# A change to a kernel

A Trainium2 kernel in raw Bass. Each change is traced through the code before it is run; then its result is given, and at the end why.

## The inputs

From the reference program:

~~~python
D_MODEL = 1024
BATCH = 1
SEQ = 256
DEPTH = 2
MEM_LEN = 256
A_HEADS = 4
A_HEAD_DIM = 64
A_WIDTH = A_HEADS * A_HEAD_DIM
CHUNK = 128
MLA_HEADS = 8
MLA_NOPE = 64
MLA_ROPE = 32
MLA_V = 64
Q_LORA = 256
KV_LORA = 128
MLA_WIDTH = MLA_HEADS * MLA_V
Q_BLOCK = 128
ROPE_BASE = 10000.0
C_WIDTH = 256
CONV_W = 3
D_WIDTH = 256
POOL_WINDOWS = (2, 4, 8, 16)
D_GROUP = D_WIDTH // len(POOL_WINDOWS)
MIX_WIDTH = A_WIDTH + MLA_WIDTH + C_WIDTH + D_WIDTH
P_A = 2 * A_WIDTH
P_B = Q_LORA + KV_LORA + MLA_ROPE
P_C = 3 * C_WIDTH
P_D = D_WIDTH
P_IN = P_A + P_B + P_C + P_D
X_HEADS = 4
X_HEAD_DIM = D_MODEL // X_HEADS
N_EXPERTS = 16
N_GROUPS = 4
EXPERTS_PER_GROUP = N_EXPERTS // N_GROUPS
TOP_K = 2
D_FF_EXPERT = 256
ALPHA = (2 * DEPTH) ** 0.25
BETA = (8 * DEPTH) ** -0.25
EPS = 1e-6
kernel_name = "hybrid_headgroup_deepnorm_moe_trunk"
~~~

The reference program's inputs, by name, type and shape:

~~~text
x: float32 [1, 256, 1024]
mem: float32 [1, 256, 1024]
positions: int32 [1, 256]
w_in: float32 [2, 1024, 1952]
gmlp_v_norm_g: float32 [2, 256]
gmlp_w_s: float32 [2, 4, 128, 128]
gmlp_b_s: float32 [2, 4, 128]
mla_q_norm_g: float32 [2, 256]
mla_w_uq: float32 [2, 256, 768]
mla_kv_norm_g: float32 [2, 128]
mla_w_ukv: float32 [2, 128, 1024]
conv_w: float32 [2, 3, 256]
pool_w: float32 [2, 4, 64, 64]
pool_scale: float32 [2, 256]
w_out: float32 [2, 1280, 1024]
ln1_g: float32 [2, 1024]
ln1_b: float32 [2, 1024]
xattn_wq: float32 [2, 1024, 1024]
xattn_wk: float32 [2, 1024, 1024]
xattn_wv: float32 [2, 1024, 1024]
xattn_wo: float32 [2, 1024, 1024]
ln2_g: float32 [2, 1024]
ln2_b: float32 [2, 1024]
router_w: float32 [1024, 16]
router_b: float32 [16]
moe_w_gate: float32 [2, 16, 1024, 256]
moe_w_up: float32 [2, 16, 1024, 256]
moe_w_down: float32 [2, 16, 256, 1024]
ln3_g: float32 [2, 1024]
ln3_b: float32 [2, 1024]
~~~

## The kernel

This version passes the check below. Parts that the changes do not touch are left out, as marked.

~~~python
from contextlib import ExitStack
import numpy as np
import concourse.bass as bass
from concourse import mybir
F32 = mybir.dt.float32
F32R = mybir.dt.float32r
BF16 = mybir.dt.bfloat16
I32 = mybir.dt.int32
ALU = mybir.AluOpType
ACT = mybir.ActivationFunctionType
AX_X = mybir.AxisListType.X
P = 128
# ... lines 13 to 19 left out
X_HEADS = 4
N_GROUPS, PER_GROUP = 4, 4
# ... lines 22 to 32 left out
RAW_SLOTS = 6
# ... lines 34 to 45 left out
def ring_jobs():
    jobs = [(f"xa{i}", "dve") for i in range(4)]
    jobs += [("cq", "act"), ("ckv", "dve"), ("v", "act"), ("ssq", "dve"), ("ssk", "dve"), ("u", "act"),
             ("rb0", "dve"), ("b", "act")]
    jobs += [("qn0", "act"), ("qn1", "act"), ("qr", "dve"), ("qrs", "dve"), ("kn0", "act"), ("kn1", "act"),
             ("vv0", "act"), ("vv1", "act")]
    jobs += [("s0", "act"), ("s1", "act"), ("c", "act"), ("s2", "act"), ("s3", "act"), ("wst", "act"), ("h", "act"),
             ("pt0", "act"), ("pt1", "act"), ("s4", "act"), ("s5", "act"), ("d", "act")]
    jobs += [(f"mt{i}", "dve") for i in range(4)]
    jobs += [("pv0", "dve"), ("xk0", "act"), ("mix", "dve"), ("pt2", "act"), ("pt3", "act"), ("s6", "act"),
             ("s7", "act"), ("xk1", "act"), ("pv1", "dve"), ("pt4", "act"), ("pt5", "act"), ("xk2", "act"),
             ("yd", "dve"), ("pv2", "dve"), ("pt6", "act"), ("pt7", "act"), ("pv3", "dve"), ("xk3", "act")]
# ... lines 58 to 65 stand in the diff
    return jobs
def hybrid_trunk_kernel(nc, x, mem, positions, w_in, gmlp_v_norm_g, gmlp_w_s, gmlp_b_s, mla_q_norm_g,
                        mla_w_uq, mla_kv_norm_g, mla_w_ukv, conv_w, pool_w, pool_scale, w_out, ln1_g,
                        ln1_b, xattn_wq, xattn_wk, xattn_wv, xattn_wo, ln2_g, ln2_b, router_w, router_b,
                        moe_w_gate, moe_w_up, moe_w_down, ln3_g, ln3_b, rope_freq, rope_sign, pool_inv, pair_order, out):
    _, SEQ, D = x.shape
    DEPTH = w_in.shape[0]
    E = router_w.shape[1]
    T = SEQ // P
    DC = D // P
    MIX = w_out.shape[1]
    YC = MIX // P
    FF = moe_w_gate.shape[3]
    QL = mla_w_uq.shape[1]
    ALPHA = float((2 * DEPTH) ** 0.25)
    assert T == 2 and DC == 8 and YC == 10 and FF == 256 and E == 16 and QL == 256
# ... lines 82 to 84 left out
    while MISC % 4:
        raise AssertionError(f"{MISC} ring jobs: the banks must come round with the layer")
# ... lines 87 to 94 left out
        by = JOBS[i][1]
# ... lines 96 to 99 left out
    def used(u, l):
        return l * UNITS + (u + 1 + SPLIT_SLOTS)
    def split(u, l):
        return l * UNITS + (u + 1 + RAW_SLOTS)
    with ExitStack() as ctx:
        def sb(name, shape, dt=F32):
            return ctx.enter_context(nc.sbuf_tensor(name, shape, dt))
        def sem(name):
            return ctx.enter_context(nc.semaphore(name))
# ... lines 109 to 111 left out
        X = sb("X", [P, T, D])
        x_hi = sb("x_hi", [P, DC, SEQ], F32R)
        x_lo = sb("x_lo", [P, DC, SEQ], F32R)
        mem_kT = sb("mem_kT", [P, T * D])
        y_hi = sb("y_hi", [P, YC, SEQ], F32R)
# ... lines 117 to 130 left out
        ident = sb("ident", [P, P])
# ... lines 132 to 134 left out
        order = sb("order", [P, 2, PER_GROUP, PER_GROUP])
        pinv = sb("pinv", [P, 2, PAD + 1])
        rw = sb("rw", [P, 3 * P], F32R)
        rw_hi, rw_lo = (rw[:, i * P:(i + 1) * P].rearrange("p (c e) -> p c e", c=DC) for i in range(2))
# ... lines 139 to 151 left out
        before = sb("before", [P, P])
        slots = sb("slots", [P, P], BF16)
        place = sb("place", [P, T, N_GROUPS])
# ... lines 155 to 190 left out
        kT = mem_kT[:].rearrange("p (c n) -> p c n", c=DC)
        xv = at(2048, T, D)
        qT = at(4096, DC, SEQ)
# ... lines 194 to 200 left out
        precede = at(4352, 8, PER_GROUP * PER_GROUP)
        precede2 = at(4480, 8, PER_GROUP * PER_GROUP)
        w_third = [rounded("w_third_hi", 6000, 2048), rounded("w_third_lo", 8048, 2048)]
        xn_hi = rounded("xn_hi", 0, T, DC, P)
        xn_lo = rounded("xn_lo", 2048, T, DC, P)
        s_t = at(4096, 2, FF)
        s_th = wsT[:].rearrange("p a b -> p (a b)").rearrange("p (a b) -> p a b", a=2)
        to_token = rounded("to_token", 4608, N_GROUPS, SEQ)
        ang = at(2048, 4, SEQ)
        pos_i = at(3072, SEQ)
        rwraw = at(3328, DC, E)
        ring = ctx.enter_context(nc.psum_tensor("ring", [P, 4, 512], F32))
        quad = ctx.enter_context(nc.psum_tensor("quad", [P, 4, 512], F32))
        def bank(name):
# ... lines 215 to 220 stand in the diff
        hi_done = sem("hi_done")
        split_done = sem("split_done")
        unit_used = sem("unit_used")
        misc_ready = sem("misc_ready")
        act_emptied = sem("act_emptied")
        dve_emptied = sem("dve_emptied")
        quad_free = sem("quad_free")
        quad_v = sem("quad_v")
        ident_ready = sem("ident_ready")
        sp_passed = sem("sp_passed")
        pe_passed = sem("pe_passed")
        act_passed = sem("act_passed")
        xhi_done = sem("xhi_done")
        start_full = sem("start_full")
        pre_full = sem("pre_full")
        const_full = sem("const_full")
        small_full = sem("small_full")
        ln_full = sem("ln_full")
        ln_read = sem("ln_read")
        ln_var = sem("ln_var")
        ln_rstd = sem("ln_rstd")
        x_ready = sem("x_ready")
        ws_masked = sem("ws_masked")
# ... lines 244 to 268 left out
        slots_ready = sem("slots_ready")
        gathered = sem("gathered")
        gath_hi = sem("gath_hi")
        gath_lo = sem("gath_lo")
        slot_gated = sem("slot_gated")
        to_token_done = sem("to_token_done")
# ... lines 275 to 280 stand in the diff
        moe_tanh = sem("moe_tanh")
        h_ready = sem("h_ready")
        rope_arg = sem("rope_arg")
        rope_sined = sem("rope_sined")
        rwhi = sem("rwhi")
# ... lines 286 to 288 left out
        def gate_unit(k):
            return U_MOE + (2 * k if k < 2 else 3 * k - 2)
        def up_unit(k):
            return U_MOE + (1 if k == 0 else 3 * k)
        def down_unit(k):
            return U_MOE + 3 * k + 5 if k < E - 2 else UNITS - E + k
# ... lines 295 to 302 left out
        KV_PIECES = ((slice(0, 160), slice(0, 160)), (slice(160, 176), slice(144, 160)), (slice(176, 192), slice(128, 144)))
        def kv_views(dst):
            return (dst[:, 1 % SPLIT_SLOTS, 0:DC * KV_COLS].rearrange("p (k n) -> p k n", k=DC),
                    raw[:, 1 % RAW_SLOTS, 0:DC * 160].rearrange("p (k n) -> p k n", k=DC))
        @block.sync
        def _(sp):
            def load(u, l, src, shape, i=0):
                sp.wait_ge(split_done, split(u, l) - RAW_SLOTS + i)
                sp.sem_inc(sp_passed, 1)
                n = int(np.prod(shape))
                dst = raw[:, u % RAW_SLOTS, 0:n].rearrange("p (a b) -> p a b", a=shape[0])
                sp.dma_start(dst, src).then_inc(raw_full[u % RAW_SLOTS], 16)
            def by_columns(w, c0, n):
                return w[:, c0:c0 + n].rearrange("(p c) n -> p c n", c=DC)
            def expert(l, e, what, u, i):
                if what == "d":
                    load(u, l, moe_w_down[l, e].rearrange("(c p) n -> p c n", p=P), (2, D), i)
                else:
                    w = moe_w_gate if what == "g" else moe_w_up
                    load(u, l, w[l, e].rearrange("(p c) n -> p c n", c=DC), (DC, FF), i)
            with nc.allow_non_contiguous_dma(reason="small vectors, one element a partition"):
                sp.dma_start(pos_i.bitcast(I32), positions[0].partition_broadcast(P)).then_inc(pre_full, 16)
                sp.dma_start(freq[:, 0:1], rope_freq.rearrange("(p a) -> p a", a=1)).then_inc(pre_full, 16)
                sp.dma_start(freq[:, 1:2], rope_sign.rearrange("(p a) -> p a", a=1)).then_inc(pre_full, 16)
            for t in range(T):
                sp.dma_start(X[:, t, :], x[0, t * P:(t + 1) * P, :]).then_inc(start_full, 16)
            sp.dma_start(rwraw, router_w.rearrange("(p c) e -> p c e", c=DC)).then_inc(pre_full, 16)
            with sp.Fori(0, DEPTH) as l:
                first = {"u": 0, "v": 256, "cq": 512, "ckv": 768, "b": 928, "c": 1184, "h": 1440, "d": 1696}
                for u, name in enumerate(IN_UNITS):
                    n = 160 if name == "ckv" else 256
                    load(u, l, by_columns(w_in[l], first[name], n), (DC, n))
                for i in range(K_EARLY):
                    load(K_UNITS[i], l, by_columns(xattn_wk[l], 256 * i, 256), (DC, 256))
                for i, (c0, n) in enumerate(OUT_CHUNKS):
                    src = w_out[l, c0 * P:(c0 + n) * P, :].rearrange("(c p) n -> p c n", p=P)
                    load(U_OUT + i, l, src, (n, D))
                for i in range(K_EARLY, 4):
                    load(K_UNITS[i], l, by_columns(xattn_wk[l], 256 * i, 256), (DC, 256))
                for i in range(4):
                    load(U_V + i, l, xattn_wv[l].rearrange("(p c) n -> p c n", c=DC)[:, 2 * i:2 * i + 2, :], (2, D))
                for i in range(4):
                    load(U_Q + i, l, by_columns(xattn_wq[l], 256 * i, 256), (DC, 256))
# ... lines 346 to 348 left out
                for k in range(2):
                    expert(l, k, "g", gate_unit(k), 0)
                    expert(l, k, "u", up_unit(k), 0)
                with sp.Fori(0, STEPS) as i:
                    for k in (2, 3):
                        expert(l, i * 2 + k, "g", gate_unit(k), i * 6)
                        expert(l, i * 2 + (k - 2), "d", down_unit(k - 2), i * 6)
                        expert(l, i * 2 + k, "u", up_unit(k), i * 6)
                for k in (E - 2, E - 1):
                    expert(l, k, "d", down_unit(k), 0)
            for t in range(T):
                sp.wait_ge(x_ready, T + 3 * T * DEPTH - T + t + 1)
                sp.dma_start(out[0, t * P:(t + 1) * P, :], X[:, t, :]).then_inc(stored, 16)
            sp.wait_ge(stored, 16 * T)
        SMALL_LAYER = 16 * 17
        @block.gpsimd
        def _(pool):
            nc.gpsimd.memset(ident[:], 0.0)
# ... lines 367 to 371 left out
            nc.gpsimd.affine_select(out=ident[:], in_=ident[:], compare_op=ALU.not_equal, fill=1.0, base=0,
# ... lines 373 to 377 left out
            nc.gpsimd.iota(slots[:], pattern=[[1, P]], base=0, channel_multiplier=0,
# ... lines 379 to 404 left out
            for l in range(DEPTH):
# ... lines 406 to 429 left out
                for t in range(T):
                    nc.gpsimd.tensor_tensor(xn_lo[:, t], X[:, t, :].rearrange("p (q c) -> p c q", c=DC),
# ... lines 432 to 438 left out
        def _(act):
            def hi(u, l, n, i=0):
# ... lines 441 to 444 left out
                act.wait_ge(unit_used, used(slot_before(u), l) + (i * 6 if not isinstance(i, int) else 0))
                for a in range(2):
                    s = slice(a * n // 2, (a + 1) * n // 2)
                    nc.scalar.copy(unit_slot(u, 0, n)[:, s], raw[:, u % RAW_SLOTS, s]).then_inc(hi_done, 1)
            def hi_rotary(l):
                act.wait_ge(raw_full[1], l * (UNITS // RAW_SLOTS * 16) + 16)
                act.wait_ge(unit_used, used(1 - SPLIT_SLOTS, l))
                h, r = kv_views(w_hi)
                for d, sl in KV_PIECES:
                    nc.scalar.copy(h[:, :, d], r[:, :, sl])
                act.drain().then_inc(hi_done, 1)
                act.drain().then_inc(hi_done, 1)
            def move(name, l, dst, src, scale=1.0, unit=None):
                if unit is None:
                    act.wait_ge(misc_ready, misc_done(name, l))
                else:
                    act.wait_ge(unit_used, used(unit, l))
                nc.scalar.activation(dst, src, ACT.Copy, scale=scale).then_inc(act_emptied, 1)
            def x_high(name, l):
                for j in range(4):
                    act.wait_ge(misc_ready, misc_done(f"{name}{j}", l))
                    t, c = j // 2, 4 * (j % 2)
                    nc.scalar.copy(x_hi[:, c:c + 4, t * P:(t + 1) * P],
# ... lines 468 to 477 left out
                act.drain().then_inc(act_emptied, 1)
            def probs_t(h, l):
                if h >= 2:
                    act.wait_ge(misc_ready, misc_done(f"pv{h // 2 - 1}", l))
                move(f"pt{h}", l, probsT[:, h % 2, :], bank(f"pt{h}")[:, 0:384])
# ... lines 483 to 488 stand in the diff
            act.drain().then_inc(rope_sined, 1)
            act.wait_ge(pre_full, 16 * 4)
            nc.scalar.copy(rw_hi, rwraw).then_inc(rwhi, 1)
            NORMAL = 2048
            size = {1: DC * 160, U_OUT + 4: D, U_OUT + 5: D}
            with act.Fori(0, DEPTH) as l:
                def ahead(u):
                    hi(u + SPLIT_SLOTS, l, size.get(u + SPLIT_SLOTS, NORMAL))
                hi(0, l, NORMAL)
                x_high("xa", l)
# ... lines 499 to 554 left out
                for t in range(T):
                    for a in range(2):
                        last = nc.scalar.copy(xv[:, t, 512 * a:512 * a + 512], quad[:, 2 * t + a, :])
                last.then_inc(quad_v, 1)
                for i in range(4):
                    move(f"xq{i}", l, qT[:, 2 * i:2 * i + 2, :], bank2(f"xq{i}"), scale=256.0 ** -0.5, unit=U_Q + i)
                    ahead(U_Q + i)
                for h in range(X_HEADS):
                    act.wait_ge(xmax_ready, l * X_HEADS + (h + 1))
                    for t in range(T):
                        nc.scalar.activation(xprobs[:, h, 256 * t:256 * t + 256],
# ... lines 566 to 575 stand in the diff
                act.wait_ge(y_ready, l * 11 + 11)
                for k in range(3):
                    hi(U_MOE + k, l, NORMAL)
                x_high("xc", l)
                move("rt0", l, logitsT, bank("rt0")[:, 0:SEQ])
                act.wait_ge(misc_ready, misc_done("rt1", l))
                nc.scalar.activation(rt[:, 1], bank("rt1")[:, 0:SEQ].rearrange("p (t e) -> p t e", t=T)[:, :, 0:E],
                                     ACT.Exp, scale=-1.0).then_inc(act_emptied, 1)
                for t in range(T):
                    last = nc.scalar.copy(xn_hi[:, t], X[:, t, :].rearrange("p (q c) -> p c q", c=DC))
                last.then_inc(xn_hi_done, 1)
                def tanh(dst, src, g_unit, i=0):
                    act.wait_ge(unit_used, used(g_unit, l) + i)
                    nc.scalar.activation(dst, src, ACT.Tanh, scale=0.5).then_inc(moe_tanh, 1)
                act.wait_ge(fits_ready, l + 1)
                act.sem_inc(act_passed, 1)
                with act.If(act.value_load(fits[0:1, 0:1], min_val=0, max_val=1)):
                    act.sem_inc(act_emptied, 8)
                    def gather_high(pair):
# ... lines 595 to 617 stand in the diff
                        hi(up_unit(k), l, NORMAL)
                        tanh(s_th[:, k % 2, :], ring[:, 0, 0:FF], gate_unit(k))
                        turned_high(k - 1)
                        hi(up_unit(k) + 1, l, NORMAL)
                        if k >= 5 and k % PER_GROUP == 1:
                            out_high(k // PER_GROUP - 1)
                        hi(up_unit(k) + 2, l, NORMAL)
                    turned_high(E - 1)
                    out_high(N_GROUPS - 1)
                with act.Else():
# ... lines 628 to 630 left out
                    tanh(m_th, ring[:, 0, :], gate_unit(0))
                    def step(k, i, e):
                        hi(up_unit(k), l, NORMAL, i)
                        act.wait_ge(dve_emptied, l * DVE_LAYER + e * 2 + (DVE_AHEAD + 2 * k - 1))
                        tanh(m_th, ring[:, 2 * (k % 2), :], gate_unit(k), i if isinstance(i, int) else i * 6)
                        hi(up_unit(k) + 1, l, NORMAL, i)
                        hi(up_unit(k) + 2, l, NORMAL, i)
                    step(1, 0, 0)
                    with act.Fori(0, STEPS) as i:
                        step(2, i, i * 2)
                        step(3, i, i * 2)
# ... lines 642 to 648 stand in the diff
                for a in range(2):
                    c = l * (2 * UNITS) + (2 * u + a + 1)
                    dve.wait_ge(hi_done, c + i * 12 if not isinstance(i, int) else c)
                    s = slice(a * n // 2, (a + 1) * n // 2)
                    last = nc.vector.tensor_tensor(unit_slot(u, 1, n)[:, s], raw[:, u % RAW_SLOTS, s],
                                                   unit_slot(u, 0, n)[:, s].bitcast(F32), ALU.subtract)
                last.then_inc(split_done, 1)
# ... lines 656 to 662 left out
            def x_low(name, l, n):
                for j in range(4):
                    dve.wait_ge(xhi_done, l * 16 + (4 * n + j + 1))
                    t, c = j // 2, 4 * (j % 2)
                    s = (slice(None), slice(c, c + 4), slice(t * P, (t + 1) * P))
                    nc.vector.tensor_tensor(x_lo[s], bank(f"{name}{j}").rearrange("p (a b) -> p a b", a=4),
                                            x_hi[s].bitcast(F32), ALU.subtract).then_inc(dve_emptied, 1)
            def split_y(c, n, src):
                nc.vector.tensor_copy(y_hi[:, c:c + n, :], src)
                dve.drain()
                nc.vector.tensor_tensor(y_lo[:, c:c + n, :], src, y_hi[:, c:c + n, :].bitcast(F32),
# ... lines 674 to 704 left out
            def layer_norm(n, l, done, count, meanwhile=(None, None)):
                def add(t):
                    for a in range(2):
                        s = slice(512 * a, 512 * a + 512)
# ... lines 709 to 719 left out
                def affine(t):
# ... lines 721 to 726 left out
                    dve.drain().then_inc(x_ready, 1)
# ... lines 728 to 734 left out
                dve.wait_ge(ln_full, l * 96 + 32 * (n + 1))
                affine(0)
                stats(1)
                if meanwhile[1]:
                    meanwhile[1]()
# ... lines 740 to 747 stand in the diff
            dve.drain()
            nc.vector.tensor_scalar(a0, a0, freq[:, 0:1], None, ALU.mult)
            dve.drain()
            nc.vector.tensor_scalar(a1, a0, 1.0 / TWO_PI, None, ALU.mult)
            dve.drain()
# ... lines 753 to 769 left out
            nc.vector.tensor_tensor(rw_lo, rwraw, rw_hi.bitcast(F32), ALU.subtract)
# ... lines 771 to 773 left out
            size = {1: DC * 160, U_OUT + 4: D, U_OUT + 5: D}
            with dve.Fori(0, DEPTH) as l:
                def split_pair(i):
                    dve.wait_ge(misc_ready, misc_done(f"pv{i}", l))
                    src = bank(f"pv{i}")[:, 0:SEQ]
                    nc.vector.tensor_copy(y_hi[:, 2 + i, :], src)
                    dve.drain()
                    nc.vector.tensor_tensor(y_lo[:, 2 + i, :], src, y_hi[:, 2 + i, :].bitcast(F32), ALU.subtract)
# ... lines 782 to 791 left out
                dve.wait_ge(unit_used, used(1, l))
# ... lines 793 to 900 left out
                halves = ((slice(0, 64), 0, pb_), (slice(64, P), 0, pc), (slice(0, 64), 1, pb_), (slice(64, P), 1, pc))
# ... lines 902 to 936 left out
                layer_norm(0, l, unit_used, used(U_K_LATE - 1, l), (lambda: (ahead(U_K_LATE - 1), ahead(U_K_LATE)), lambda: ahead(U_V)))
# ... lines 938 to 943 left out
                for h in range(X_HEADS):
# ... lines 945 to 947 left out
                for h in range(X_HEADS):
# ... lines 949 to 955 left out
                for h in range(X_HEADS):
                    dve.wait_ge(act_emptied, emptied(f"cpv{h}", l))
# ... lines 958 to 962 left out
                layer_norm(1, l, unit_used, used(U_O + 3, l))
# ... lines 964 to 976 left out
                def ranks(v, r, n):
                    N = PER_GROUP
# ... lines 979 to 993 left out
                grv = group_rank.rearrange("p (t g) -> p t g", t=T)
                four = [[PER_GROUP, 8], [1, PER_GROUP]]
# ... lines 996 to 1000 left out
                ranks(group_score, view(group_rank, [[N_GROUPS, T], [1, N_GROUPS]]), T)
# ... lines 1002 to 1004 left out
                nc.vector.tensor_tensor(view(weight, four), view(weight, four), view(group_rank, [[1, 8], [0, PER_GROUP]]),
# ... lines 1006 to 1012 left out
                dve.drain().then_inc(gates_ready, 1)
                dve.wait_ge(placed, l + 1)
                counts = bank("rt0")[:, 256:256 + 3 * N_GROUPS]
                nc.vector.tensor_copy(place[:].rearrange("p t g -> p (t g)"), counts[:, 0:T * N_GROUPS])
                nc.vector.tensor_reduce(grp[:, 0, 12:13], counts[:, T * N_GROUPS:], AX_X, ALU.max)
# ... lines 1018 to 1034 stand in the diff
                        dve.wait_ge(moe_tanh, l * E + (k + 1))
                        nc.vector.scalar_tensor_tensor(s_t[:, k % 2, :], s_th[:, k % 2, :], 1.0, ring[:, 0, 0:FF],
                                                       ALU.add, ALU.mult).then_inc(dve_emptied, 1)
                    def times_up(k):
                        dve.drain()
                        dve.wait_ge(unit_used, used(up_unit(k), l))
                        nc.vector.scalar_tensor_tensor(s_t[:, k % 2, :], s_t[:, k % 2, :], slot_gates[:, k:k + 1],
                                                       ring[:, 1, 0:FF], ALU.mult, ALU.mult).then_inc(dve_emptied, 1)
                    def turned_low(k):
                        dve.wait_ge(turned_hi, l * E + (k + 1))
# ... lines 1045 to 1052 stand in the diff
                        last.then_inc(out_split, 1)
                    gather_low(0)
                    dve.wait_ge(slot_gated, l + 1)
                    nc.vector.tensor_scalar(slot_gates[:], quad[:, 0, 0:E], 0.5, None, ALU.mult)
                    gated(0)
                    for k in range(1, E):
                        times_up(k - 1)
                        if k == E // 2:
                            gather_low(1)
                        lo(up_unit(k), l, NORMAL)
                        gated(k)
                        turned_low(k - 1)
# ... lines 1065 to 1072 stand in the diff
                    def hidden(par, gates_of, u, i, e):
                        t = m_t[:, par, :]
                        dve.wait_ge(moe_tanh, l * E + (e + 1))
                        nc.vector.scalar_tensor_tensor(t, m_th, 1.0, ring[:, 2 * par, :], ALU.add,
                                                       ALU.mult).then_inc(dve_emptied, 1)
                        dve.drain()
                        dve.wait_ge(unit_used, used(u, l) + i)
                        nc.vector.tensor_tensor(t, t, ring[:, 2 * par + 1, :], ALU.mult).then_inc(dve_emptied, 1)
# ... lines 1081 to 1084 left out
                        nc.vector.tensor_copy(y_hi[:, 2 * par:2 * par + 2, :], t2)
                        dve.drain()
                        nc.vector.tensor_tensor(y_lo[:, 2 * par:2 * par + 2, :], t2,
                                                y_hi[:, 2 * par:2 * par + 2, :].bitcast(F32),
# ... lines 1089 to 1101 left out
                    hidden(0, gate_rows(2), up_unit(2), 0, 2)
                    lo_step(3, 0)
                    with dve.Fori(1, STEPS) as i:
                        hidden(1, gate_rows(i * 2 + 1), up_unit(3) - 6, i * 6, i * 2 + 1)
                        lo_step(2, i)
# ... lines 1107 to 1113 stand in the diff
        @block.tensor
        def _(pe):
            mm = nc.tensor.matmul
            def free(name, l):
                i = INDEX[name]
# ... lines 1119 to 1124 left out
            def three(out, a_hi, a_lo, b_hi, b_lo, first, last):
                mm(out, a_hi, b_hi, start=first, stop=False)
                mm(out, a_hi, b_lo, start=False, stop=False)
                return mm(out, a_lo, b_hi, start=False, stop=last)
# ... lines 1129 to 1131 left out
            def rows_out(out, u, cols, l, n=256):
                h, lw = unit_views(u, DC, n)
                for k in range(DC):
                    r = three(out, cols(h[:, k, :]), cols(lw[:, k, :]), x_hi[:, k, :], x_lo[:, k, :], k == 0, k == DC - 1)
                return r
            def project(name, u, l, wait=True):
# ... lines 1138 to 1141 left out
                r.then_inc(unit_used, 1)
            def into_quad(a_hi, a_lo, c0, n, u, l, first, last, i=0, values=False):
                pe.wait_ge(split_done, split(u, l) + i)
                h, lw = unit_views(u, n, D)
                for t in range(T):
                    s = slice(t * P, (t + 1) * P)
                    for k in range(n):
                        for a in range(2):
                            r = three(quad[:, 2 * t + a, :], a_hi[:, c0 + k, s], a_lo[:, c0 + k, s],
                                      h[:, k, 512 * a:512 * a + 512], lw[:, k, 512 * a:512 * a + 512],
                                      first and k == 0, last and k == n - 1)
                    if last and t == 0 and not values:
                        r.then_inc(quad_ready, 1)
                r.then_inc(unit_used, 1)
            def transpose_x(name, l, n):
                for j in range(4):
# ... lines 1158 to 1160 left out
                    else:
                        pe.wait_ge(x_ready, l * (3 * T) + (n * T + t + 1))
                    o = free(f"{name}{j}", l)
                    for c in range(4):
                        src = (mem_in if name == "mt" else X)[:, t, :].rearrange("p (q c) -> p c q", c=DC)[:, c0 + c, :]
                        r = nc.tensor.transpose(o[:, c * P:(c + 1) * P], src, ident[:])
                    r.then_inc(misc_ready, 1)
            pe.sem_inc(unit_used, SPLIT_SLOTS)
            pe.wait_ge(ident_ready, 1)
            pe.sem_inc(misc_ready, PRO)
            def scores(h, l):
                o = free(f"s{h}", l)
                n0, r0 = 64 * (h % 2), 32 * (h % 4)
                for t in range(T):
                    q, k = slice(t * P, (t + 1) * P), slice(0, (t + 1) * P)
# ... lines 1176 to 1179 left out
            def probs_t(h, l):
                pe.wait_ge(probs_ready, l * MLA_HEADS + (h + 1))
                o = free(f"pt{h}", l)
                for j, c in enumerate((0, 128, 256)):
                    r = nc.tensor.transpose(o[:, c:c + 128], probs[:, h % 4, c:c + 128], ident[:])
                r.then_inc(misc_ready, 1)
            def attend(i, l):
                o = free(f"pv{i}", l)
                pe.wait_ge(act_emptied, emptied(f"pt{2 * i + 1}", l))
                for h in (2 * i, 2 * i + 1):
                    rows = slice(64 * (h % 2), 64 * (h % 2) + 64)
# ... lines 1191 to 1195 left out
            with pe.Fori(0, DEPTH) as l:
# ... lines 1197 to 1202 left out
                rows_out(o[:, SEQ:], 1, lambda v: v[:, KV_COLS - P:], l, n=KV_COLS).then_inc(unit_used, 1)
                pe.wait_ge(split_done, split(2, l))
                o = free("v", l)
                h, lw = unit_views(2, DC, 256)
                for t in range(T):
                    s = slice(t * P, (t + 1) * P)
                    for k in range(DC):
                        r = three(o[:, t * 256:(t + 1) * 256], x_hi[:, k, s], x_lo[:, k, s], h[:, k, :], lw[:, k, :],
                                  k == 0, k == DC - 1)
                r.then_inc(unit_used, 1)
# ... lines 1213 to 1223 left out
                for j in range(4):
                    r = mm(o[:, j * P:(j + 1) * P], rs[:, j:j + 1].to_broadcast([P, P]), ident[:], start=True, stop=True)
# ... lines 1226 to 1260 left out
                for h in range(A_HEADS):
                    r = nc.tensor.transpose(o[:, h * CHUNK:(h + 1) * CHUNK], ws[:, h, :], ident[:])
# ... lines 1263 to 1293 left out
                pe.sem_inc(pe_passed, 1)
                for g in range(4):
                    rows = slice(64 * (g % 2), 64 * (g % 2) + 64)
# ... lines 1297 to 1299 left out
                def out_unit(i, need):
                    c0, n = OUT_CHUNKS[i]
                    pe.wait_ge(y_ready, l * 11 + need)
                    into_quad(y_hi, y_lo, c0, n, U_OUT + i, l, i == 0, i == len(OUT_CHUNKS) - 1)
# ... lines 1304 to 1322 left out
                for h in range(X_HEADS):
                    o = free(f"cs{h}", l)
                    pe.wait_ge(act_emptied, emptied(f"xq{h}", l))
                    for t in range(T):
                        for c in range(2):
# ... lines 1328 to 1334 stand in the diff
                        for t in range(T):
                            c = 256 * m + 128 * t
# ... lines 1337 to 1342 stand in the diff
                        for m in range(2):
                            r = mm(o[:, c * SEQ:(c + 1) * SEQ], xv[:, m, 256 * h + 128 * c:256 * h + 128 * c + P],
                                   xprobsT[:, h % 2, 256 * m:256 * m + 256], start=m == 0, stop=m == 1)
                    r.then_inc(misc_ready, 1)
                for i in range(4):
                    pe.wait_ge(y_ready, l * 11 + (8 + i))
                    into_quad(y_hi, y_lo, 2 * i, 2, U_O + i, l, i == 0, i == 3)
# ... lines 1350 to 1352 left out
                for k in range(DC):
                    r = three(o[:, 0:SEQ], rw[:, k * E:k * E + P], rw[:, P + k * E:2 * P + k * E], x_hi[:, k, :],
                              x_lo[:, k, :], k == 0, k == DC - 1)
# ... lines 1356 to 1358 left out
                for t in range(T):
                    r = nc.tensor.transpose(o[:, t * P:(t + 1) * P], logitsT[:, t * P:(t + 1) * P], ident[:])
                r.then_inc(misc_ready, 1)
                pe.wait_ge(member_ready, l + 1)
                counts = bank("rt0")[:, 256:256 + 3 * N_GROUPS]
# ... lines 1364 to 1370 left out
                pe.wait_ge(fits_ready, l + 1)
                pe.sem_inc(pe_passed, 1)
                with pe.If(pe.value_load(fits[0:1, 0:1], min_val=0, max_val=1)):
                    pe.sem_inc(misc_ready, 8)
                    def gather(pair):
# ... lines 1376 to 1385 stand in the diff
                                    last = mm(o, xn_lo[:, t, 2 * r + c, :], sl, start=False, stop=t == T - 1)
                            last.then_inc(gathered, 1)
                    def project_slots(b, u, g):
                        pe.wait_ge(split_done, split(u, l))
                        h, lw = unit_views(u, DC, FF)
                        s = slice(P * (g % 2), P * (g % 2) + P)
                        for c in range(DC):
                            r = three(ring[:, b, 0:FF], x_hi[:, c, s], x_lo[:, c, s], h[:, c, :], lw[:, c, :],
                                      c == 0, c == DC - 1)
                        r.then_inc(unit_used, 1)
                    def turn(k):
                        pe.wait_ge(dve_emptied, l * DVE_LAYER + (DVE_AHEAD + 2 * (k + 1)))
                        for c in range(2):
                            r = nc.tensor.transpose(ring[:, 1, FF + c * P:FF + (c + 1) * P],
                                                    s_t[:, k % 2, c * P:(c + 1) * P], ident[:])
                        r.then_inc(turned, 1)
                    def down(k):
                        pe.wait_ge(split_done, split(down_unit(k), l))
                        pe.wait_ge(h_ready, l * E + (k + 1))
# ... lines 1405 to 1416 stand in the diff
                        for t in range(T):
                            for a in range(2):
                                for i, y in enumerate((y_hi, y_lo)):
                                    r = mm(quad[:, 2 * t + a, :], to_token[:, g, t * P:(t + 1) * P],
                                           y[:, 2 + 2 * a:4 + 2 * a, :].rearrange("p a b -> p (a b)"),
                                           start=g == 0 and i == 0, stop=g == N_GROUPS - 1 and i == 1)
# ... lines 1423 to 1428 stand in the diff
                    pe.wait_ge(gates_ready, l + 1)
                    pe.wait_ge(quad_free, l * (3 * T) + 2 * T)
                    for g in range(N_GROUPS):
                        for t in range(T):
# ... lines 1433 to 1444 stand in the diff
                            gather(1)
                            pe.wait_ge(gath_lo, l * 8 + 8)
                        elif k:
                            pe.wait_ge(dve_emptied, l * DVE_LAYER + (DVE_AHEAD + 2 * k - 1))
# ... lines 1449 to 1454 stand in the diff
                            scatter(k // PER_GROUP - 1)
                        if k >= 2:
                            down(k - 2)
                        if k:
                            pe.wait_ge(h_ready, l * E + k)
                        project_slots(1, up_unit(k), k // PER_GROUP)
# ... lines 1461 to 1463 left out
                    scatter(N_GROUPS - 1).then_inc(moe_done, 1)
                with pe.Else():
                    pe.wait_ge(gates_ready, l + 1)
                    for i in range(8):
                        o = free(f"gb{i}", l)
                        for j in range(2):
                            for t in range(T):
                                r = mm(o[:, j * SEQ + t * P:j * SEQ + (t + 1) * P],
                                       gates[:, t, 2 * i + j:2 * i + j + 1].to_broadcast([P, P]), ident[:],
                                       start=True, stop=True)
                        r.then_inc(misc_ready, 1)
                    def moe_in(b, u, i):
                        pe.wait_ge(split_done, split(u, l) + i)
                        for c in range(2):
                            r = rows_out(ring[:, b, c * SEQ:(c + 1) * SEQ], u, lambda v: v[:, c * P:(c + 1) * P], l)
                        r.then_inc(unit_used, 1)
                    def moe_down(par, u, i, e, first=False, last=False):
                        pe.wait_ge(h_ready, l * E + (e + 1))
                        into_quad(y_hi, y_lo, 2 * par, 2, u, l, first, last, i)
                    pe.wait_ge(act_emptied, emptied("gb7", l))
                    for k in range(2):
                        moe_in(2 * k, gate_unit(k), 0)
                        moe_in(2 * k + 1, up_unit(k), 0)
                    pe.wait_ge(quad_free, l * (3 * T) + 2 * T)
                    def step(k, i, e, first=False):
                        pe.wait_ge(dve_emptied, l * DVE_LAYER + e * 2 + (DVE_AHEAD + 2 * k - 2))
                        moe_in(2 * (k % 2), gate_unit(k), i)
                        moe_down(k % 2, down_unit(k - 2), i, e + (k - 2), first=first)
# ... lines 1492 to 1495 left out
                        step(2, i * 6, i * 2)
                        step(3, i * 6, i * 2)
                    moe_down(0, down_unit(E - 2), 0, E - 2)
                    moe_down(1, down_unit(E - 1), 0, E - 1, last=True)
                    pe.sem_inc(gathered, 8)
# ... lines 1501 to 1506 stand in the diff
        'xattn_wk', 'xattn_wv', 'xattn_wo', 'ln2_g', 'ln2_b', 'router_w', 'router_b', 'moe_w_gate', 'moe_w_up',
        'moe_w_down', 'ln3_g', 'ln3_b']
def shape_constants():
    half = ROPE // 2
    row = np.arange(P)
# ... lines 1512 to 1514 left out
    for g, w in enumerate(POOL_WINDOWS):
        rows = slice(64 * (g % 2), 64 * (g % 2) + 64)
        inv[rows, g // 2, 0] = 1.0 / w
        inv[rows, g // 2, 1:] = w / np.minimum(np.arange(1, PAD + 1), w)
    n = np.arange(PER_GROUP)
# ... lines 1520 to 1536 left out
~~~

## The check

Each version is built for the chip and then run in the instruction-level simulator with its race detector on. The run must end, and the outputs must be finite and agree with the reference within bounds. A version can fail by a data race, a semaphore race, a deadlock, NaN or inf, wrong values, a read of memory that it has not written, or a refusal by the build. The simulator fills memory that was never written with NaN and refuses most reads of bytes that still belong to an earlier tile.

## Change 1, to the kernel above

~~~diff
--- before.py
+++ after.py
@@ -58,8 +58,9 @@
     jobs += [(f"xb{i}", "dve") for i in range(4)]
     jobs += [(f"xq{i}", "act") for i in range(4)]
     jobs += [(f"cs{i}", "act") for i in range(4)]
+    jobs += [("cpt0", "act")]
     for i in range(4):
-        jobs += [(f"cpt{i}", "act"), (f"cpv{i}", "act")]
+        jobs += ([(f"cpt{i + 1}", "act")] if i < 3 else []) + [(f"cpv{i}", "act")]
     jobs += [(f"xc{i}", "dve") for i in range(4)]
     jobs += [("rt0", "act"), ("rt1", "act")]
     jobs += [(f"gb{i}", "act") for i in range(8)]
@@ -215,6 +216,8 @@
             return ring[:, INDEX[name] % 4, :]
         def to_slot(t):
             return (y_hi, y_lo)[t][:, 8:10, :].rearrange("p a b -> p (a b)")
+        def gather_bank(pair, r):
+            return ring[:, r % (2 if pair else 4), :]
         def bank2(name):
             return bank(name).rearrange("p (a b) -> p a b", a=2)
         raw_full = [sem(f"raw_full{i}") for i in range(RAW_SLOTS)]
@@ -275,6 +278,7 @@
         to_token_moved = sem("to_token_moved")
         turned = sem("turned")
         turned_hi = sem("turned_hi")
+        half_out = sem("half_out")
         out_hi = sem("out_hi")
         out_split = sem("out_split")
         moe_done = sem("moe_done")
@@ -483,6 +487,8 @@
             def gelu_t(n, l):
                 act.wait_ge(gelu_arg, l * 2 + (n + 1))
                 nc.scalar.activation(th, gt, ACT.Tanh, scale=GELU_SCALE).then_inc(gelu_tanh, 1)
+            act.wait_ge(start_full, 16 * T)
+            act.sem_inc(x_ready, T)
             act.wait_ge(rope_arg, 1)
             nc.scalar.activation(rope_cos[:], ang[:, 2, :], ACT.Sin)
             nc.scalar.activation(rope_sin[:], ang[:, 3, :], ACT.Sin)
@@ -566,10 +572,14 @@
                                              bank(f"cs{h}")[:, 256 * t:256 * t + 256], ACT.Exp,
                                              bias=smax[:, h, t:t + 1], accum_out=ssum[:, h, t:t + 1])
                     act.drain().then_inc(act_emptied, 1)
-                for h in range(X_HEADS):
+                def x_probs_t(h):
                     if h >= 2:
                         act.wait_ge(misc_ready, misc_done(f"cpv{h - 2}", l))
                     move(f"cpt{h}", l, xprobsT[:, h % 2, :], bank(f"cpt{h}"))
+                x_probs_t(0)
+                for h in range(X_HEADS):
+                    if h + 1 < X_HEADS:
+                        x_probs_t(h + 1)
                     move(f"cpv{h}", l, qT[:, 2 * h:2 * h + 2, :], bank2(f"cpv{h}"))
                 ahead(U_O)
                 ahead(U_O + 1)
@@ -595,23 +605,24 @@
                         for r in range(4):
                             act.wait_ge(gathered, l * 8 + (4 * pair + r + 1))
                             nc.scalar.copy(x_hi[:, 2 * r:2 * r + 2, :],
-                                           ring[:, r % 2, :].rearrange("p (a b) -> p a b", a=2)).then_inc(gath_hi, 1)
+                                           gather_bank(pair, r).rearrange("p (a b) -> p a b", a=2)).then_inc(gath_hi, 1)
                     def turned_high(k):
                         act.wait_ge(turned, l * E + (k + 1))
                         nc.scalar.copy(y_hi[:, k % 2, :], ring[:, 1, FF:2 * FF]).then_inc(turned_hi, 1)
                     def out_high(g):
-                        act.wait_ge(unit_used, used(down_unit(PER_GROUP * g + PER_GROUP - 1), l))
+                        act.wait_ge(half_out, l * N_GROUPS + (g + 1))
                         for a in range(2):
-                            last = nc.scalar.copy(y_hi[:, 2 + 2 * a:4 + 2 * a, :],
-                                                  ring[:, 2 + a, :].rearrange("p (a b) -> p a b", a=2))
-                        last.then_inc(out_hi, 1)
+                            if a:
+                                act.wait_ge(unit_used, used(down_unit(PER_GROUP * g + PER_GROUP - 1), l))
+                            nc.scalar.copy(y_hi[:, 2 + 2 * a:4 + 2 * a, :],
+                                           ring[:, 2 + a, :].rearrange("p (a b) -> p a b", a=2)).then_inc(out_hi, 1)
                     gather_high(0)
+                    tanh(s_th[:, 0, :], ring[:, 0, 0:FF], gate_unit(0))
                     act.wait_ge(to_token_done, l + 1)
                     for a in range(2):
                         last = nc.scalar.copy(to_token[:, 2 * a:2 * a + 2, :],
                                               ring[:, 2 + a, :].rearrange("p (a b) -> p a b", a=2))
                     last.then_inc(to_token_moved, 1)
-                    tanh(s_th[:, 0, :], ring[:, 0, 0:FF], gate_unit(0))
                     for k in range(1, E):
                         if k == E // 2:
                             gather_high(1)
@@ -642,7 +653,7 @@
                     act.sem_inc(gath_hi, 8)
                     act.sem_inc(to_token_moved, 1)
                     act.sem_inc(turned_hi, E)
-                    act.sem_inc(out_hi, N_GROUPS)
+                    act.sem_inc(out_hi, 2 * N_GROUPS)
         @block.vector
         def _(dve):
             def lo(u, l, n, i=0):
@@ -740,8 +751,6 @@
                 affine(1)
             dve.sem_inc(split_done, RAW_SLOTS)
             dve.sem_inc(dve_emptied, PRO)
-            dve.wait_ge(start_full, 32)
-            dve.sem_inc(x_ready, T)
             dve.wait_ge(pre_full, 16 * 3)
             a0, a1, a2, a3 = (ang[:, i, :] for i in range(4))
             nc.vector.tensor_copy(a0, pos_i.bitcast(I32))
@@ -1018,17 +1027,17 @@
                 dve.drain()
                 nc.vector.tensor_scalar(fits[:], grp[:, 0, 12:13], float(P), None, ALU.is_le)
                 dve.drain().then_inc(fits_ready, 1)
+                for g in range(N_GROUPS):
+                    for t in range(T):
+                        nc.vector.tensor_scalar(to_slot(t)[:, g * P:(g + 1) * P], slots[:], place[:, t, g:g + 1],
+                                                grv[:, t, g:g + 1], ALU.is_equal, ALU.mult)
+                dve.drain().then_inc(slots_ready, 1)
                 with dve.If(dve.value_load(fits[0:1, 0:1], min_val=0, max_val=1)):
-                    for g in range(N_GROUPS):
-                        for t in range(T):
-                            nc.vector.tensor_scalar(to_slot(t)[:, g * P:(g + 1) * P], slots[:], place[:, t, g:g + 1],
-                                                    grv[:, t, g:g + 1], ALU.is_equal, ALU.mult)
-                    dve.drain().then_inc(slots_ready, 1)
                     def gather_low(pair):
                         for r in range(4):
                             dve.wait_ge(gath_hi, l * 8 + (4 * pair + r + 1))
                             nc.vector.tensor_tensor(x_lo[:, 2 * r:2 * r + 2, :],
-                                                    ring[:, r % 2, :].rearrange("p (a b) -> p a b", a=2),
+                                                    gather_bank(pair, r).rearrange("p (a b) -> p a b", a=2),
                                                     x_hi[:, 2 * r:2 * r + 2, :].bitcast(F32),
                                                     ALU.subtract).then_inc(gath_lo, 1)
                     def gated(k):
@@ -1045,8 +1054,8 @@
                         nc.vector.tensor_tensor(y_lo[:, k % 2, :], ring[:, 1, FF:2 * FF], y_hi[:, k % 2, :].bitcast(F32),
                                                 ALU.subtract).then_inc(h_ready, 1)
                     def out_low(g):
-                        dve.wait_ge(out_hi, l * N_GROUPS + (g + 1))
                         for a in range(2):
+                            dve.wait_ge(out_hi, l * 2 * N_GROUPS + (2 * g + a + 1))
                             last = nc.vector.tensor_tensor(y_lo[:, 2 + 2 * a:4 + 2 * a, :],
                                                            ring[:, 2 + a, :].rearrange("p (a b) -> p a b", a=2),
                                                            y_hi[:, 2 + 2 * a:4 + 2 * a, :].bitcast(F32), ALU.subtract)
@@ -1065,8 +1074,9 @@
                         lo(up_unit(k) + 1, l, NORMAL)
                         if k >= 5 and k % PER_GROUP == 1:
                             out_low(k // PER_GROUP - 1)
+                        if k == E - 1:
+                            times_up(k)
                         lo(up_unit(k) + 2, l, NORMAL)
-                    times_up(E - 1)
                     turned_low(E - 1)
                     out_low(N_GROUPS - 1)
                 with dve.Else():
@@ -1107,7 +1117,6 @@
                         hidden(0, gate_rows(i * 2 + 2), up_unit(2), i * 6, i * 2 + 2)
                         lo_step(3, i)
                     hidden(1, gate_rows(E - 1), up_unit(E - 1), 0, E - 1)
-                    dve.sem_inc(slots_ready, 1)
                     dve.sem_inc(gath_lo, 8)
                     dve.sem_inc(out_split, N_GROUPS)
                 layer_norm(2, l, moe_done, l + 1)
@@ -1328,7 +1337,7 @@
                             r = mm(o[:, t * 256:(t + 1) * 256], qT[:, 2 * h + c, t * P:(t + 1) * P], kT[:, 2 * h + c, :],
                                    start=c == 0, stop=c == 1)
                     r.then_inc(misc_ready, 1)
-                for h in range(X_HEADS):
+                def x_probs_t(h):
                     pe.wait_ge(xprobs_ready, l * X_HEADS + (h + 1))
                     o = free(f"cpt{h}", l)
                     for m in range(2):
@@ -1337,6 +1346,10 @@
                             r = nc.tensor.transpose(o[:, c:c + P], xprobs[:, h, 256 * t + 128 * m:256 * t + 128 * m + P],
                                                     ident[:])
                     r.then_inc(misc_ready, 1)
+                x_probs_t(0)
+                for h in range(X_HEADS):
+                    if h + 1 < X_HEADS:
+                        x_probs_t(h + 1)
                     o = free(f"cpv{h}", l)
                     pe.wait_ge(act_emptied, emptied(f"cpt{h}", l))
                     for c in range(2):
@@ -1376,10 +1389,10 @@
                         for r in range(4):
                             if r < 2 and pair:
                                 pe.wait_ge(dve_emptied, l * DVE_LAYER + (DVE_AHEAD + E - 1 + r))
-                            elif r >= 2:
+                            elif pair:
                                 pe.wait_ge(gath_lo, l * 8 + (4 * pair + r - 1))
                             for c in range(2):
-                                o = ring[:, r % 2, c * 2 * P:(c + 1) * 2 * P]
+                                o = gather_bank(pair, r)[:, c * 2 * P:(c + 1) * 2 * P]
                                 for t in range(T):
                                     sl = (y_hi, y_lo)[t][:, 8 + pair, :]
                                     mm(o, xn_hi[:, t, 2 * r + c, :], sl, start=t == 0, stop=False)
@@ -1405,12 +1418,14 @@
                         if k % PER_GROUP == 0 and k:
                             pe.wait_ge(out_split, l * N_GROUPS + k // PER_GROUP)
                         h, lw = unit_views(down_unit(k), 2, D)
-                        for c in range(2):
-                            s = slice(c * P, (c + 1) * P)
-                            for a in range(2):
+                        for a in range(2):
+                            for c in range(2):
+                                s = slice(c * P, (c + 1) * P)
                                 r = three(ring[:, 2 + a, :], y_hi[:, k % 2, s], y_lo[:, k % 2, s],
                                           h[:, c, 512 * a:512 * a + 512], lw[:, c, 512 * a:512 * a + 512],
                                           k % PER_GROUP == 0 and c == 0, k % PER_GROUP == PER_GROUP - 1 and c == 1)
+                            if k % PER_GROUP == PER_GROUP - 1 and a == 0:
+                                r.then_inc(half_out, 1)
                         r.then_inc(unit_used, 1)
                     def scatter(g):
                         pe.wait_ge(out_split, l * N_GROUPS + (g + 1))
@@ -1423,6 +1438,13 @@
                             if g == N_GROUPS - 1 and t == 0:
                                 r.then_inc(quad_ready, 1) if a == 1 else None
                         return r
+                    def to_token_turns():
+                        for g in range(N_GROUPS):
+                            for t in range(T):
+                                c = (g % 2) * SEQ + t * P
+                                r = nc.tensor.transpose(ring[:, 2 + g // 2, c:c + P],
+                                                        to_slot(t)[:, g * P:(g + 1) * P].bitcast(F32), ident[:])
+                        r.then_inc(to_token_done, 1)
                     pe.wait_ge(slots_ready, l + 1)
                     pe.wait_ge(xn_lo_done, l + 1)
                     gather(0)
@@ -1433,12 +1455,6 @@
                             r = mm(quad[:, 0, 4 * g:4 * g + 4], to_slot(t)[:, g * P:(g + 1) * P].bitcast(F32),
                                    gates[:, t, 4 * g:4 * g + 4], start=t == 0, stop=t == T - 1)
                     r.then_inc(slot_gated, 1)
-                    for g in range(N_GROUPS):
-                        for t in range(T):
-                            c = (g % 2) * SEQ + t * P
-                            r = nc.tensor.transpose(ring[:, 2 + g // 2, c:c + P],
-                                                    to_slot(t)[:, g * P:(g + 1) * P].bitcast(F32), ident[:])
-                    r.then_inc(to_token_done, 1)
                     pe.wait_ge(gath_lo, l * 8 + 4)
                     for k in range(E):
                         if k == E // 2:
@@ -1449,6 +1465,8 @@
                         project_slots(0, gate_unit(k), k // PER_GROUP)
                         if k:
                             turn(k - 1)
+                        else:
+                            to_token_turns()
                         if k == 2:
                             pe.wait_ge(to_token_moved, l + 1)
                         if k >= 6 and k % PER_GROUP == 2:
@@ -1501,6 +1519,7 @@
                     pe.sem_inc(slot_gated, 1)
                     pe.sem_inc(to_token_done, 1)
                     pe.sem_inc(turned, E)
+                    pe.sem_inc(half_out, N_GROUPS)
                     pe.drain().then_inc(moe_done, 1)
 _INS = ['x', 'mem', 'positions', 'w_in', 'gmlp_v_norm_g', 'gmlp_w_s', 'gmlp_b_s', 'mla_q_norm_g', 'mla_w_uq',
         'mla_kv_norm_g', 'mla_w_ukv', 'conv_w', 'pool_w', 'pool_scale', 'w_out', 'ln1_g', 'ln1_b', 'xattn_wq',
~~~

### Trace

Step 1. Hunks in order.
- Jobs: cpt/cpv order becomes cpt0, cpt1, cpv0, cpt2, cpv1, cpt3, cpv2, cpv3 (ring banks, `misc_ready`, `act_emptied`).
- `gather_bank`: pair 0 uses ring banks 0..3, pair 1 banks 0..1. New semaphore `half_out`.
- ACT start: waits `start_full` and adds T to `x_ready`. The DVE pair of lines goes.
- ACT `x_probs_t`: one head ahead (`xprobsT`, `qT`).
- ACT `gather_high`, `out_high` (per half, `out_hi` twice a group), tanh(0) ahead of the `to_token` copy; Else adds 8 to `out_hi`.
- DVE: `to_slot` writes and `slots_ready` move ahead of the If; `out_low` waits per half; `times_up(15)` moves before the last `lo`; the Else loses its `slots_ready` increment.
- PE: attention reorder; gather waits; `down` with `a` outside `c`; `to_token_turns` after gate 0; Else adds 4 to `half_out`.

Step 2. Job order. PE issues cpt0, then h=0: cpt1, cpv0; h=1: cpt2, cpv1; h=2: cpt3, cpv2; h=3: cpv3. ACT runs the same sequence, and so does the list. The count stays 8, so later indices do not move. With cs0 at index a, cpt0 is a+4, cpt1 a+5, cpv0 a+6, cpt2 a+7, cpv1 a+8, cpt3 a+9, cpv2 a+10, cpv3 a+11. The body of `free` is left out; it is called by name with every job, and names and order agree.

Step 3. Can `xprobsT` be overwritten early? cpt2 goes to slot 0, which cpv0 reads. ACT waits `misc_done("cpv0")` before that move. cpt3 to slot 1 waits for cpv1. cpt1 to slot 1 in a new layer follows the previous layer's cpv3 by the chain through all later jobs. PE waits `emptied(f"cpt{h}")` before cpv h. Is there a cycle? At h=1 ACT waits for cpt2, which PE issues after cpv0 and which needs `xprobs_ready` 3. ACT emptied cs0..3 before that, so DVE can supply it. cpt3 likewise needs only cpv1 on ACT's side, and PE issues cpv1 before cpt3's consumer matters: PE order is cpv1, cpt3, cpv2. ACT is at move cpv1, then cpt3. No cycle. `qT` is overwritten from cpv0 onward, after all cs matmuls, which precede it on PE.

Step 4. `x_ready`. ACT waits 32 on `start_full`, then adds 2. PE's first wait is 1. DVE adds only in `layer_norm`, after PE work that itself passed these waits, so the two incrementers are ordered. Does DVE touch X with no wait on its DMA? Its first X access in layer norm 0 lies behind `unit_used` from PE, whose transposes waited on `x_ready`, which stands behind `start_full`. The final SP wait, 3*T*DEPTH+t+1, still counts T initial ones. DVE's rope work reads `pos_i` and `freq` behind `pre_full` 48, not X, so removing the `start_full` wait takes no guard from it. SP issues these loads without waiting for ACT.

Step 5. Gather pair 0 in banks 2 and 3 has no wait in `gather`. What last used them? Counting the list: xa 4, through b 12, vv1 20, h 27, d 32, mt 36, xk3 54, xb 58, xq 62, cs 66, cpv 74, xc 78, so rt0 is 78 (bank 2) and rt1 79 (bank 3), taking INDEX as position; xc0..3 hold 2, 3, 0, 1. Bank 2 also holds `counts`. DVE reads `counts` into `place` and `grp`, then drains, then writes `to_slot`, then drains into `slots_ready`; PE waits `slots_ready` before `gather(0)`. ACT's exp of rt1 must precede the ranking that DVE builds; the DVE wait line is left out, but the ranking consumes `rt[:, 1]`. All bank readers are therefore finished.

Step 6. Gather readers. ACT waits `gathered` r+1 and reads bank r; DVE waits `gath_hi` r+1 and reads bank r. PE meanwhile writes only later banks, so no same-bank pair overlaps; the Trainium skill's PSUM page makes bank by quadrant the danger. For pair 1, r=2 waits `gath_lo` 8l+5, the low pass of r=0, and writes bank 0; r=3 waits 8l+6, bank 1. r=0 waits dve_emptied +15 = gated(7), and r=1 waits +16 = times_up(7), which DVE issues after turned_low(6). Both free their banks.

Step 7. After `gath_lo` 8l+4, gate 0 goes to bank 0, then `to_token_turns` writes banks 2 and 3. All four gather banks have been read. ACT order: gather_high(0), tanh(0) on `unit_used` of gate 0, then `to_token_done`. PE order: gate 0, turns, up 0. DVE's `slot_gated` wait is met before PE needs gated(0) at k=1. No cycle. down(0) at k=2 writes banks 2/3 after `to_token_moved`. `to_slot` survives until gather(1), since out halves use columns 2:6 and h uses 0:2. `to_token` at 4608 begins where `s_t` (4096+512) ends.

Step 8. Hoisted `to_slot` writes. Earlier readers of y[8:10] are out-projection matmuls, and the O projection uses 0..7; both lie behind layer norms that DVE has passed. Dense code shown uses y[0:4]. `slots_ready` gains exactly one per layer on either branch, so l+1 holds. The place where Else gate rows live is left out.

Step 9. `down`. For k=4g the start is at c=0 in each bank, the first write there; the stop is at k=4g+3, c=1. The accumulation set per bank is the same. `half_out` hangs on the final bank-2 matmul of k=4g+3; the Trainium skill's PSUM page says engine-attached increments fire on completion. ACT then reads bank 2 while PE writes bank 3: different banks. For a=1 ACT waits `unit_used`. DVE waits out_hi 8l+1 for g=0 a=0, 8l+2 for a=1, and 8l+8 for g=3 a=1; Else adds 8. DVE on bank 2 beside ACT on bank 3 is separate.

Step 10. Does the earlier write of y_hi[2:4] hit scatter(g-1)? Scatter(0) is at k=6, and down(7) at k=9, so PE finished the reads first; scatter(2) at k=14 against down(15) in the tail. PE's next start in bank 2, down(4g+4), waits `out_split`, which follows both halves.

Step 11. `times_up(15)` inside k=15 waits for up 15. PE needs for it: lo(up 15), down(13) with unit U_MOE+44 (split at k=14), and h_ready 15 from turned_low(14). All precede it on DVE. out_split 3, needed by down(12), came at k=13. Nothing before up 15 needs the last unit, U_MOE+47. The count keeps gated(15)=31, times_up(15)=32, so turn(15)'s wait of 32 stands. `s_t` is drained first inside `times_up`.

Step 12. Weighing. No printed line yields a fault. The riskiest access is gather(0) into banks 2 and 3, closed by `pe.wait_ge(slots_ready, l + 1)` behind DVE's drained reads of `counts`. Next is bank 2 read during bank 3 writes, closed by `act.wait_ge(half_out, ...)`. The remaining doubt lies in left-out lines (the PE tail, the Else storage, the rt1 wait). The forecast is that the version passes.

Verdict before the run: it passes the check (chance of passing: 88 in 100).

### Result

The version failed with a semaphore race.

~~~text
SemaphoreRace: DVE (I-1698) waits for semaphore $120 pre_full >= 48, which can be met by SP (I-57) (incremented it to 16), SP (I-58) (incremented it to 32), SP (I-59) (incremented it to 48) and also by SP (I-58) (incremented it to 32), SP (I-59) (incremented it to 48), SP (I-62) (incremented it to 64): on hardware the wait may pass after either.
~~~

## Trying a fix

The message says that the DVE wait for `pre_full >= 48` may be met by I-57, I-58 and I-59, or by I-58, I-59 and I-62. In the code SP raises `pre_full` for `pos_i`, both `freq` columns and, after the two `X` loads, `rwraw`. These are four increments of 16, with no SP wait between them. DMA completions are unordered, so 48 can arrive while `pos_i` is still loading. Deleting `dve.wait_ge(start_full, 32)` set it off; that wait likely delayed DVE until all four had landed. A repair must leave no increment uncounted. Waiting for 64 does so. Restoring the deleted wait would not order `rwraw`, and a separate semaphore would touch more lines. ACT already waits for 64; no other printed wait on `pre_full` counts a part.

~~~diff
--- before.py
+++ after.py
@@ -752,5 +752,5 @@
             dve.sem_inc(split_done, RAW_SLOTS)
             dve.sem_inc(dve_emptied, PRO)
-            dve.wait_ge(pre_full, 16 * 3)
+            dve.wait_ge(pre_full, 16 * 4)
             a0, a1, a2, a3 = (ang[:, i, :] for i in range(4))
             nc.vector.tensor_copy(a0, pos_i.bitcast(I32))
~~~

A total of 64 needs all four completions, so only one set of increments meets the wait and `pos_i` and `freq` have landed. SP issues the four loads before its first wait, so no cycle arises. No count changes. The remaining risk is a second fault that the early stop hid: the two incrementers of `x_ready`, the hoisted `to_slot` writes beside left-out dense storage, or the new bank use. The trace's printed orderings make that less likely. Chance of passing: 87 in 100.

The patched version passed the check.

The run confirms that the patched version passes; it was not run on a chip. Counting all four loads cures the fault, but it orders more than needed: the rope work now also waits for `rwraw` and, by the order of increments described below, for the `X` loads issued before it, which the deleted wait had waited for. No run tested a hunk of change 1 alone. The cause says the deleted wait "likely delayed DVE until all four had landed"; it never covered the fourth load, only the three before the `X` loads. "A repair must leave no increment uncounted" is too strict: an uncounted increment is safe when it is ordered after the wait or after the increments that the wait counted. "Restoring the deleted wait would not order `rwraw`" is no ground against that repair: the parent had that wait, left `rwraw` uncounted and passed. Change 1 with the wait restored was not run.

## Why change 1 failed

The parent version waited for the same partial count, but DVE first ran `dve.wait_ge(start_full, 32)`. The Trainium skill's DMA page says that a semaphore increment lands only after every earlier write of its SDMA engine, across queues. The `X` loads span 128 partitions, so they use all 16 engines and come behind the three small loads. The full 32 therefore covers those loads and their increments: 48 was already reached by the right three, and a further increment from `rwraw` could not matter. That the checker credits this same order is inferred. Change 1 moved that wait to ACT and left DVE without it.

The deciding rule is on the same page: DMAs in flight on one semaphore can fill each other's count, which was seen on trn2 as stale reads. A chip could read stale `pos_i` or `freq` in the failing version; this was not run.

The trace in hindsight. Step 4 went wrong: "DVE's rope work reads `pos_i` and `freq` behind `pre_full` 48, not X, so removing the `start_full` wait takes no guard from it." It treated 48 as proof of the first three loads and asked only whether DVE reads `X`. The fourth increment was printed, `sp.dma_start(rwraw, ...).then_inc(pre_full, 16)`, and ACT's `act.wait_ge(pre_full, 16 * 4)` shows the total. The removed wait guarded bytes that its own loads did not write.

Step 12's "No printed line yields a fault" falls with it; its doubt was placed on left-out lines, while the fault was in printed ones. The patched version keeps the bank uses, the job order and the other counts of change 1, and the check found no second fault in them.

To carry over. When a change removes or moves a wait on DMA loads, total every DMA increment on the semaphores that the same engine waits on next. If a following wait asks for less than the total in flight, find what proved the intended loads had landed, and whether the removed wait was it.
